# A change to a kernel

A Trainium2 kernel in Tile. Each change is traced through the code before it is run; then its result is given, and at the end why.

## The inputs

From the reference program:

~~~python
D_MODEL = 1024
BATCH = 1
SEQ = 512
DEPTH = 2
DEC_BATCH = 1
DEC_SEQ = 32
PAST_LEN = 128
CHUNK = 64
N_MEM = 256
BRANCH = 2 * D_MODEL
MIX_W = 3 * D_MODEL // 2
MEM_W = D_MODEL // 2
MEM_HEADS = 4
MEM_HD = MEM_W // MEM_HEADS
RW_HD = 64
RW_HEADS = MIX_W // RW_HD
LORA = 64
RW_PROJ = 3 * MIX_W + 2 * LORA
RW_IN = RW_PROJ + MEM_W + BRANCH
DF_HD = 64
DF_HEADS = MIX_W // (2 * DF_HD)
DF_VD = 2 * DF_HD
DF_IN = 3 * MIX_W + MEM_W + BRANCH
Q_BLOCK = 128
N_RWKV = (DEPTH + 1) // 2
N_DIFF = DEPTH // 2
EPS = 1e-6
GN_EPS = 64e-5
NEG_INF = -1e30
kernel_name = 'hybrid_rwkv7_diffattn_stream_step'
~~~

The reference program's inputs, by name, type and shape:

~~~text
x_prompt: float32 [1, 512, 1024]
mem_prompt: float32 [1, 256, 1024]
x_sample: float32 [1, 32, 1024]
state_rwkv: float32 [1, 1, 24, 64, 64]
state_shift: float32 [1, 1, 4736]
cache_k: float32 [1, 1, 128, 12, 128]
cache_v: float32 [1, 1, 128, 12, 128]
cache_mem_k: float32 [2, 1, 256, 4, 128]
cache_mem_v: float32 [2, 1, 256, 4, 128]
norm_w: float32 [2, 1024]
mem_norm_w: float32 [2, 1024]
w_mem_k: float32 [2, 1024, 512]
w_mem_v: float32 [2, 1024, 512]
w_out: float32 [2, 2048, 1024]
final_norm_w: float32 [1024]
rw_in: float32 [1, 1024, 7296]
rw_mu: float32 [1, 4736]
rw_w0: float32 [1, 1536]
rw_w_up: float32 [1, 64, 1536]
rw_a0: float32 [1, 1536]
rw_a_up: float32 [1, 64, 1536]
rw_k_k: float32 [1, 1536]
rw_k_a: float32 [1, 1536]
rw_r_k: float32 [1, 24, 64]
rw_ln_w: float32 [1, 1536]
rw_ln_b: float32 [1, 1536]
df_in: float32 [1, 1024, 7168]
df_lq1: float32 [1, 64]
df_lk1: float32 [1, 64]
df_lq2: float32 [1, 64]
df_lk2: float32 [1, 64]
df_subln: float32 [1, 128]
~~~

## The kernel

This version passes the check below. Parts that the changes do not touch are left out, as marked.

~~~python
import math
from contextlib import ExitStack
from itertools import chain, islice
import concourse.bass as bass
import concourse.tile as tile
from concourse import mybir
from concourse.masks import make_identity
F32 = mybir.dt.float32
F32R = mybir.dt.float32r
BF16 = mybir.dt.bfloat16
I32 = mybir.dt.int32
AF = mybir.ActivationFunctionType
ALU = mybir.AluOpType
AX = mybir.AxisListType
P = 128
D = 1024
KT = D // P
TP = 512
TS = 32
T = TP + TS
TH = T // 2
NS = 16
MIXW = 1536
NPAIR = MIXW // P
NMEM = 256
MH = 4
RW_PROJ = 3 * MIXW + 128
NPROJ = RW_PROJ // P
EPS = 1e-6
# ... lines 30 to 36 left out
HNB = 3
NGATED = 4
MADE = 6
HOP, MAIN = 0.27, 0.126
HOPV = (0.0, 0.57, 0.29)
LATER = 0.75
FULL = ("full", 0, 0, 0)
PLAN = [
# ... lines 45 to 67 left out
MEMPE = 4.8
SHIFTED, KEPT = 13, 24
# ... lines 70 to 76 left out
FILL0 = [4, 4, 4, 4, 2, 6, 2, 2, 2, 6, 2, 18, 4, 4, 2, 2, 0, 8, 12, 4, 8, 14, 10, 6, 14, 2, 0, 2, 2, 2, 2, 2, 2]
FILL1 = [6, 14, 8, 4, 2, 4, 2, 2, 2, 8, 0, 10, 0, 2, 8, 8, 6, 4, 6, 6, 8, 18, 12, 8, 10, 0, 0, 0, 0, 4]
FILL2 = [4, 6, 6, 6, 2, 2, 0, 4, 0, 6, 2, 6, 4, 6]
# ... lines 80 to 85 stand in the diff
CW = 9 * 65
CU = 8 * 65 + 33
ZW = 9 * P
class Queue:
    def __init__(self, trunk, engine):
        self.trunk, self.engine, self.last = trunk, engine, None
# ... lines 92 to 94 left out
class Trunk:
    def __init__(self, ctx, tc, a, outs):
        self.ctx, self.tc, self.nc, self.a, self.o = ctx, tc, tc.nc, a, outs
    def pool(self, name, bufs, space=None, ctx=None, side=None):
        kw = {"reuse_waits": "tile", "side": side} if space is None else {"space": space}
        return (ctx or self.ctx).enter_context(self.tc.tile_pool(name=name, bufs=bufs, **kw))
    def order(self, later, first):
        self.tc.add_manual_dep(later.ins, first.ins.name, mybir.DependencyInfo(
            mybir.DependencyClass.NoSync, mybir.DependencyReason.DATA), reason="order")
    def tie(self, queue, ins):
        if self.ordered:
            if queue.last is not None:
# ... lines 107 to 115 stand in the diff
        self.ve.tensor_tensor(t[:], t[:], x, ALU.mult)
        self.ve.scalar_tensor_tensor(y, t[:], 1.5 * f, y, ALU.add, ALU.mult)
        self.ve.tensor_tensor(t[:], y, y, ALU.mult)
        self.ve.tensor_tensor(t[:], t[:], x, ALU.mult)
        self.ve.scalar_tensor_tensor(t[:], t[:], -10.0 / 3.0 * f ** 2, t[:], ALU.add, ALU.mult)
        self.ve.scalar_tensor_tensor(y, t[:], 5.0 * f ** 4, y, ALU.add, ALU.mult)
    def params(self, p, name, rows, queue=None):
        t = p.tile([P, P], F32, name=name)
        r0 = 0
        for src, n in rows:
            (queue or self.se).dma_start(t[r0 : r0 + n, :], src)
            r0 += n
        return t, r0
    def columns(self, par, name, pool=None, tag="m"):
        src, n = par
        out = self.c.tile([P, n], F32, name=name)
        ps = (pool or self.psm).tile([P, 512], F32, tag=tag, name="ps_par")
# ... lines 133 to 182 left out
        for c0, n, base in ((0, 4, 0), (4, 1, -2)):
# ... lines 184 to 221 left out
    def pads(self, t):
        for c0 in (1024 + 32, 1024 + 96):
            self.nc.gpsimd.memset(t[:, c0 : c0 + 32], 0.0)
    def load(self, src, c0):
        h = KT // 2
# ... lines 227 to 233 stand in the diff
        if self.made:
            return self.made.pop(0)
        w, todo = self.split(self.early.pop(0) if self.early else self.load(src, c0))
        for fn, _ in todo:
            fn()
# ... lines 239 to 249 stand in the diff
        lo = self.wp.tile([P, KT, P], F32R, tag="wlo", name="wlo", bufs=2)
        todo = []
        for q in range(2):
            k = slice(q * KT // 2, (q + 1) * KT // 2)
            todo.append((lambda k=k, q=q: self.ae.copy(hi[:, k], raw[q][:]), 0.0))
            todo.append((lambda k=k, q=q: self.ve.tensor_tensor(lo[:, k], raw[q][:], hi[:, k].bitcast(F32), ALU.subtract),
                         LATER))
        return (hi, lo), todo
    def put_off(self, fn, us=0.0):
        self.later.append((fn, us))
        return fn
    def until(self, fn):
        while any(f is fn for f, _ in self.later):
            self.later.pop(0)[0]()
    def some(self, room):
        us, self.place_no = 0.0, self.place_no + 1
        if len(self.later) > 4:
            room = LATER
        if self.later and 0 < self.later[0][1] <= room and self.place_no > self.acted + 1:
            fn, us = self.later.pop(0)
# ... lines 270 to 274 left out
    def gemm(self, blocks, xs, evac, cols=T, parts=2):
# ... lines 276 to 347 left out
            self.ident = self.c.tile([P, P], F32, name="ident")
            make_identity(self.nc, self.ident[:])
            self.ones = self.c.tile([P, P], F32, name="ones")
            self.nc.gpsimd.memset(self.ones[:], 1.0)
            ss, rs = p.tile([P, 7], F32, name="ss"), self.c.tile([P, 7], F32, name="rs")
# ... lines 353 to 400 left out
            def turned(k):
                ps = ps_t[k] = self.psc.tile([P, 512], F32, tag="c", name="ps_t")
                for i in range(4):
                    self.te.transpose(ps[:, i * P : i * P + P], xp[i][:, k * P : k * P + P], self.ident[:])
            def normed(k):
                ps, hv, c = ps_t.pop(k), self.hh[:, k, :TP], self.nw[0][:, k : k + 1]
                self.ae.activation(hv, ps[:], AF.Copy, scale=c)
                self.ve.scalar_tensor_tensor(self.hl[:, k, :TP], ps[:], c, hv.bitcast(F32), ALU.mult, ALU.subtract)
# ... lines 409 to 489 left out
        mh, ml = self.mem_tiles()
# ... lines 491 to 495 left out
    def shifted(self, j, tag, bufs, w=None):
        p = self.rp
        raw = self.raw0[0]
        self.raw0.reverse()
        made = {}
# ... lines 501 to 510 left out
        def add():
            out = made["out"]
            self.ve.scalar_tensor_tensor(out[:], raw[:, :T], self.mu[:, j : j + 1], out[:], ALU.mult, ALU.add)
# ... lines 514 to 549 left out
        nc, p, pr = self.nc, self.rp, st["pr"]
# ... lines 551 to 557 left out
        sq = p.tile([P, T], F32, tag="tmp", name="sq", bufs=2)
# ... lines 559 to 577 left out
        def turned(q, s, dst, bias):
            h = slice(s * TH, s * TH + TH)
            ps = self.psm.tile([P, 512], F32, tag="m", name="ps_wa")
            self.te.matmul(ps[:, :TH], uh[:, q, :], self.lora[q][:, h], start=True, stop=False)
            self.te.matmul(ps[:, :TH], uz[:, q, :], self.lora[q][:, h], start=False, stop=True)
            self.ae.activation(dst[:, h], ps[:, :TH], AF.Tanh, bias=col(bias), scale=0.5)
# ... lines 584 to 635 left out
        for q, c0, n in ((0, 0, TP), (1, TP, TS)):
# ... lines 637 to 710 left out
        ps = self.psm.tile([P, 512], F32, tag="m", name="ps_bts")
# ... lines 712 to 780 left out
        rows = [(slice(64, 96), slice(96, 128)), (slice(0, 32), slice(32, 64))]
# ... lines 782 to 786 left out
        ps = self.psx.tile([P, 512], F32, tag="x", name="ps_w1")
# ... lines 788 to 794 left out
        ps = self.psx.tile([P, 512], F32, tag="x", name="ps_w2")
# ... lines 796 to 801 left out
    def place(self, st, c):
# ... lines 803 to 805 left out
        A = [at[:, e, f, c // 2] if c < 8 else ats[:, f] for f in (1 - e, e)]
# ... lines 807 to 832 left out
        ps = self.psc.tile([P, 4, P], F32, tag="c", name="ps_c")
# ... lines 834 to 855 left out
        nc, pr = self.nc, st["pr"]
# ... lines 857 to 862 left out
    def rw_sample(self, st):
        nc, p, pr = self.nc, self.rb2, st["pr"]
# ... lines 865 to 868 left out
        ps = self.psm.tile([P, 4, P], F32, tag="m", name="ps_si")
        self.te.transpose(ps[:, 0, :], sl[:], self.ident[:])
        S = p.tile([P, P], F32, tag="ssi", name="ssi", bufs=1)
# ... lines 872 to 876 left out
        nc, pr, yt = self.nc, st["pr"], st["yt"]
        yield
        ps = self.psx.tile([P, 4, P], F32, tag="x", name="ps_yc")
# ... lines 880 to 897 left out
    def shift_out(self):
        ps = self.psm.tile([P, 512], F32, tag="m", name="ps_sh")
        so = self.ma.tile([2 * NPROJ, P], F32, name="sho")
# ... lines 901 to 904 left out
    def state_out(self, S, dst):
        nc, p = self.nc, self.rk0
        ps = self.psm.tile([P, 4, P], F32, tag="m", name="ps_so")
        self.te.transpose(ps[:, 0, :], S[:], self.ident[:])
        so = p.tile([P, 64], F32, tag="so", name="so", bufs=1)
# ... lines 910 to 913 left out
    def gate_evac(self, n):
        nc = self.nc
        sg = self.sg[n % SGB]
        def evac(ps, v):
# ... lines 918 to 921 left out
            done.append(self.put_off(gated, 0.43))
# ... lines 923 to 928 left out
    def gate(self, src, c0):
        self.gates += 1
        sg, _, evac = self.gate_evac(self.gates)
        self.proj(src, c0, evac)
        return sg
    def dest(self, g, sg):
# ... lines 935 to 941 stand in the diff
        nc, p, pr = self.nc, self.rk0, st["pr"]
        yt, bv = st["yt"], st["bv"]
        y = yt[:].rearrange("p i (h v) -> p (i h) v", h=2)
        s = p.tile([P, 10], F32, tag="gs", name="gs", bufs=1)
# ... lines 946 to 949 left out
        self.ve.tensor_tensor(y, y, s[:].unsqueeze(2).to_broadcast(sh), ALU.subtract)
        yield
        sq = p.tile([P, 10, 64], F32, tag="gsq", name="gsq", bufs=1)
        self.ae.activation(sq[:], y, AF.Square)
# ... lines 954 to 959 left out
        for q, c0, n in ((0, 0, TP), (1, TP, TS)):
# ... lines 961 to 979 left out
    def mem_again(self, mh, ml):
        p, w, mo = self.mp, self.mnw[1], [None] * KT
        yield
        for k in range(KT + 2):
            if k <= KT:
                t = p.tile([P, NMEM], F32, tag="memo", name="mo", bufs=2)
                self.se.dma_start(t[:], self.mscr[k // 2][:, k % 2, :] if k < KT else self.rscr[:])
                if k < KT:
                    mo[k] = t
                else:
                    self.rsb = t
            if 0 < k <= KT:
                j = k - 1
                self.ae.activation(mh[:, j, :], mo[j][:], AF.Copy, scale=w[:, j : j + 1])
            if k > 1:
                j = k - 2
                self.ve.scalar_tensor_tensor(ml[:, j, :], mo[j][:], w[:, j : j + 1], mh[:, j, :].bitcast(F32),
                                             ALU.mult, ALU.subtract)
            yield
# ... lines 999 to 1004 left out
        ps = ps_pool.tile([P, 512], F32, tag=ps_tag, name="ps_mkt")
# ... lines 1006 to 1024 left out
        src, out = self.mem_source(i, kind)
        last = None
# ... lines 1027 to 1039 left out
        ps = self.psg.tile([P, 512], F32, tag="g", name="ps_g")
# ... lines 1041 to 1050 left out
    def softmax(self, ps, n, p, pt=None):
        nc = self.nc
        maps, rows = len(ps), ps[0].shape[0]
        nm = p.tile([P, 2], F32, tag="snm", name="snm", bufs=3)
        rs = p.tile([P, 2], F32, tag="srs", name="srs", bufs=3)
# ... lines 1056 to 1063 left out
    def query_evac(self, p, bufs=1):
        q = p.tile([P, T], F32, tag="mq", name="mq", bufs=bufs)
        return q, lambda ps, v: self.ae.mul(q[:, v], ps, P ** -0.5)
    def mem_steps(self, st, i, h, p, two):
# ... lines 1068 to 1083 left out
        ps = self.psm.tile([P, 512], F32, tag="m", name="ps_ck")
# ... lines 1085 to 1087 left out
        groups, made = ((0, 1), (2, 3), (4,)), []
        def scores(tiles):
# ... lines 1090 to 1097 left out
            rs = p.tile([P, 2], F32, tag="mrs", name="mrs", bufs=2)
# ... lines 1099 to 1103 left out
        def weighted():
            tiles, pt, rs = made[-1]
# ... lines 1106 to 1108 left out
        def turned(tiles, pt, _):
            k = len(tiles)
            ps = self.psm.tile([P, 512], F32, tag="m", name="ps_mt2")
            for j in range(2):
                for u in range(k):
                    c = (j * k + u) * P
                    self.te.transpose(ps[:, c : c + P], pt[:, u, j * P : j * P + P], self.ident[:])
            c, d = tiles[0] * P, P - TS if tiles[0] == 4 else 0
            self.ae.copy(pT[:, :, c : c + k * P - d], ps[:, : 2 * k * P].rearrange("p (j c) -> p j c", j=2)[:, :, d:])
# ... lines 1118 to 1132 left out
        turned(*made[1])
        yield
        turned(*made[2])
# ... lines 1136 to 1138 left out
        pool, tag = (self.psm, "m") if self.ordered else (self.psg, "g")
        for c0, n, val in ((0, TP, mv), (TP, TS, cv)):
            po = pool.tile([P, 512], F32, tag=tag, name="ps_mo")
            for j in range(2):
                self.te.matmul(po[:, :n], val[:, j, :], pT[:, j, c0 : c0 + n], start=j == 0, stop=j == 1)
# ... lines 1144 to 1156 stand in the diff
        (self.nc.gpsimd if g % 2 and self.o1 else self.ve).tensor_tensor(lo[:], t, hi[:].bitcast(F32), ALU.subtract)
        return hi, lo
    def put_split(self, tiles):
# ... lines 1160 to 1172 stand in the diff
                came.append((g, self.fetch(p, g)))
        def ahead(n):
            for _ in range(n):
                fetch()
                if came:
                    g, t = came.pop(0)
                    o[g] = self.gated(g, *t)
# ... lines 1180 to 1241 stand in the diff
        tc = self.tc
        self.o1 = None
        self.oscr = [self.dp.tile([P, KT, T], F32, name=f"oscr{q}") for q in range(2)]
        mctx, rctx = ExitStack(), self.rctx
        with ExitStack() as ctx:
            cpool = self.pool("rwc", 1, ctx=mctx, side="right")
            ca, ma = (ctx.enter_context(ExitStack()) for _ in range(2))
# ... lines 1249 to 1267 left out
            def go(kind, pr):
                if kind == "rsq":
                    self.rsqrt(self.r20[:], self.q20[:], self.rk0, "nt")
                elif 0 <= pr < NPAIR:
                    if kind in ("inv", "back", "at"):
                        {"inv": self.rw_invert, "back": self.rw_back, "at": self.rw_at}[kind](sts[pr])
                        return
                    if (kind, pr) not in run:
                        it = run[kind, pr] = self.rw_prep(sts[pr], rkv[pr]) if kind == "prep" else make[kind](sts[pr])
                        next(it)
                    next(run[kind, pr], None)
            blocks, each = [], [0] * NPAIR
            def add(pr, src, c0, make):
                blocks.append((src, c0, make))
                if pr is not None:
                    each[pr] += 6 * KT
# ... lines 1284 to 1298 left out
            def add_mems(i, kind, hl):
                src, out = self.mem_source(i, kind)
# ... lines 1301 to 1304 left out
            mems, came, made = [{} for _ in range(MH)], [], {}
# ... lines 1306 to 1312 left out
            for pr in range(10):
# ... lines 1314 to 1319 left out
                if pr + 3 < NPAIR:
# ... lines 1321 to 1328 left out
            add_query(10, 2)
            mem_gate(11, 2)
            add_query(11, 3)
# ... lines 1332 to 1342 stand in the diff
                    wt, todo = wt
# ... lines 1344 to 1354 stand in the diff
            main = stream()
            def fill(n, each=6):
                while n > 0:
                    for _ in range(min(n, each)):
                        next(main)
# ... lines 1360 to 1362 left out
            for k, n in enumerate(FILL0):
                go("prep", 0)
                if k == 3:
                    go("rsq", 0)
# ... lines 1367 to 1378 left out
            self.zr.append(self.rb2.tile([P, ZW], F32, name="zr2"))
# ... lines 1380 to 1384 left out
            self.at.append(self.rb2.tile([P, 2, 2, 4, 2, 64], F32, name="at2"))
# ... lines 1386 to 1399 left out
            for pr in range(NPAIR):
                mplan = MPLAN.get(pr, ())
                kept = KEPT if pr + 3 == NPAIR else 0
                took = [HOP + sum(us for x in y for kind, d, us, _ in x if 0 <= pr + d < NPAIR) for y in PLAN]
                load = [HOPV[k % 3] + sum(us for x in y for kind, d, _, us in x if 0 <= pr + d < NPAIR) for k, y in enumerate(PLAN)]
# ... lines 1405 to 1446 left out
                if pr + 3 == NPAIR:
                    for _ in range(3):
                        go("prep", pr + 2)
                        fill(KEPT // 3)
                    while self.later:
                        self.later.pop(0)[0]()
                    ca.close()
                    early = self.pool("wo0e", 1, ctx=mctx, side="right")
                    self.ma = self.pool("mem0a", 1, ctx=ma, side="right")
            go("out", NPAIR - 1)
            fill(6)
            next(mit[3], None)
            fill(6)
            ma.close()
# ... lines 1461 to 1539 stand in the diff
        self.kctx.close()
    def blocks1(self):
        w = self.a["df_in"][0]
        cols = []
        for hg in range(3):
            for h in range(4 * hg, 4 * hg + 4):
                cols += [MIXW + h * P, h * P, 2 * MIXW + h * P]
            g = [3 * MIXW + 512 + h * P for h in range(4 * hg, 4 * hg + 4)]
            if hg < 2:
# ... lines 1549 to 1561 stand in the diff
                self.dfp = p = self.pool("df", 1, ctx=c2)
                m1 = c2.enter_context(ExitStack())
                mp = self.pool("mem1a", 1, ctx=m1, side="right")
# ... lines 1565 to 1569 left out
                for t in self.kz:
                    for m in range(2):
                        r = slice(64 - 64 * m, P - 64 * m)
                        nc.gpsimd.memset(t[r, m, :].bitcast(F32), 0.0)
                pe, early = [], iter(order[:MADE])
                def aside():
                    if pe:
                        made.update({g: self.gated(g, *self.fetch(pe[0], g)) for g in islice(early, 2)})
                def free():
                    m1.close()
                    pe.append(self.pool("wo1e", 1, ctx=ctx, side="right"))
                self.groups(w, p, mp, nlam, aside, free)
# ... lines 1582 to 1640 stand in the diff
        pieces, steps = list(pieces), self.steps(self.weights(w, c0), evac)
        for i in range(6 * KT):
            while pieces and pieces[0][0] <= i:
# ... lines 1644 to 1649 stand in the diff
        late = []
        for hg in range(3):
            gr = self.diff_group(hg, p)
            heads = [self.diff_head(gr, j, p, nlam) for j in range(4)]
            sgs, fins, prev = [], [], None
            step = lambda it, *at: [(i, lambda: next(it, None)) for i in at]
            def gate(c0, pieces):
                self.gates += 1
                sg, _, evac = self.gate_evac(self.gates)
                self.block(w, 3 * MIXW + 512 + c0, evac, pieces)
                return sg
            for j, (parts, it) in enumerate(heads):
                h = 4 * hg + j
# ... lines 1663 to 1677 left out
            end = self.diff_end(gr, nlam)
# ... lines 1679 to 1700 left out
            self.block(w, 3 * MIXW + st1["c"], query(st1), step(m0, 4, 14, 14) + step(m1, 20) + step(m0, 28, 40))
            sgs.append(gate(g0 + 3 * P, [fin(2, 10)] + step(m1, 22, 22, 36, 36)))
            sg0 = gate(MIXW + st0["c"], [fin(3, 10)])
            st0["gate"] = lambda sg0=sg0: sg0
            sg1 = gate(MIXW + st1["c"], step(m0, 8) + step(m1, 16, 26, 26, 38))
            st1["gate"] = lambda sg1=sg1: sg1
            late = step(m1, 8, 22)
# ... lines 1708 to 1710 left out
        return st, it
    def diff_group(self, hg, p):
        a, gr = self.a, {"hg": hg, "on": []}
# ... lines 1714 to 1720 stand in the diff
    def cached(self, gr, n):
        h = 4 * gr["hg"]
        self.se.dma_start(gr["c" + n][:], self.a["cache_" + n][0, 0, :, h : h + 4])
    def diff_head(self, gr, j, p, nlam):
        h, o = 4 * gr["hg"] + j, self.o
        st, rows = {}, [slice(0, 64), slice(64, P)]
        def parts():
# ... lines 1728 to 1739 left out
            def queries(ps, c):
                for m in range(2):
                    hi = qp[rows[m], m, c]
# ... lines 1743 to 1748 left out
        def turned(x, n):
            t = p.tile([P, 4, P], F32, tag="kt" if n == 4 else "vt", name="kt" if n == 4 else "vt", bufs=n - 3)
            ps = self.psm.tile([P, 512], F32, tag="m", name="ps_kv")
            for i in range(4):
                self.te.transpose(ps[:, i * P : i * P + P], x[:, i * P : i * P + P], self.ident[:])
            self.ae.copy(t[:], ps[:].rearrange("p (j c) -> p j c", j=4))
            self.se.dma_start(o[n][0, 0, :, h, :].rearrange("(i p) d -> p i d", p=P), t[:])
            return t
        def scores(t):
# ... lines 1758 to 1765 left out
            pt, rs = self.softmax(S, n, p)
# ... lines 1767 to 1839 left out
    def diff_end(self, gr, nlam):
        hg, p, ssb, vs, ss, o = gr["hg"], self.dfp, gr["ssb"], gr["vs"], gr["ss"], self.o
        _, srs = self.softmax([ssb[:, m, :] for m in range(2)], P + TS, p, ssb)
# ... lines 1843 to 1847 left out
        ps = self.psm.tile([P, 512], F32, tag="m", name="ps_saT")
# ... lines 1849 to 1855 left out
        for j in range(4):
            rj = slice(32 * j, 32 * j + 32)
            self.te.matmul(po[rj, :P], aT[:, rj], gr["cv"][:, j, :], start=True, stop=False,
                             tile_position=(0, 32 * j))
        for j in range(4):
            rj = slice(32 * j, 32 * j + 32)
            self.te.matmul(po[rj, :P], aT[:TS, P + 32 * j : P + 32 * j + 32], vs[:, 1, j, :], start=False, stop=True,
                             tile_position=(0, 32 * j))
# ... lines 1864 to 1873 left out
        self.te.transpose(psT[:, :P], os_[:], self.ident[:])
        oT = p.tile([P, P], F32, tag="osT", name="osT")
        self.ae.activation(oT[:], psT[:, :P], AF.Copy, scale=self.subs)
        ask = yield
        while True:
            j, sg = ask
            on = gr["on"][j]
            for t in range(4):
                self.ve.tensor_scalar(on[:, t, :], on[:, t, :], ss[:, 2, 4 * j + t : 4 * j + t + 1], None, ALU.mult)
            ps = self.psm.tile([P, 512], F32, tag="m", name="ps_oT")
            for t in range(4):
                self.te.transpose(ps[:, t * P : t * P + P], on[:, t, :], self.ident[:])
            g = self.dest(4 * hg + j, sg)
            self.ve.scalar_tensor_tensor(g[:, :TP], ps[:], self.subs, sg[:, :TP], ALU.mult, ALU.mult)
            self.ve.tensor_tensor(g[:, TP:], oT[:, 32 * j : 32 * j + 32], sg[:, TP:], ALU.mult)
            ask = yield
    def combine(self, pt, rs, n, nlam):
        nc = self.nc
        self.ve.tensor_tensor(rs[:, 1:2], rs[:, 1:2], nlam, ALU.mult)
        self.ve.tensor_scalar(pt[:, 1, :n], pt[:, 1, :n], rs[:, 1:2], None, ALU.mult)
        self.ve.scalar_tensor_tensor(pt[:, 0, :n], pt[:, 0, :n], rs[:, 0:1], pt[:, 1, :n], ALU.mult, ALU.add)
    def run(self):
        PS = bass.MemoryType.PSUM
        self.dp = self.pool("scr", 1, space=bass.MemoryType.DRAM)
        self.psg = self.pool("psg", 3, space=PS)
        self.psm = self.pool("psm", 2, space=PS)
        self.psx = self.pool("psx", 1, space=PS)
        self.psc = self.pool("psc", 2, space=PS)
        self.mem, self.out = {}, set()
# ... lines 1903 to 1905 left out
        self.te, self.ve, self.ae, self.se = (Queue(self, e) for e in (nc.tensor, nc.vector, nc.scalar, nc.sync))
# ... lines 1907 to 1909 left out
        self.hh = hp.tile([P, KT, T], F32R, name="hh")
        self.hl = hp.tile([P, KT, T], F32R, name="hl")
# ... lines 1912 to 1921 left out
        self.bv = [self.rb.tile([P, T], F32, name=f"bv{i}") for i in range(2)]
        self.kctx = ExitStack()
        self.rk0 = self.pool("rwk", 1, ctx=self.kctx, side="right")
# ... lines 1925 to 1931 stand in the diff
        self.layer1()
def tile_kernel(tc, *args):
    with ExitStack() as ctx:
        Trunk(ctx, tc, dict(zip(_INS, args)), args[len(_INS):]).run()
_INS = ['x_prompt', 'mem_prompt', 'x_sample', 'state_rwkv', 'state_shift', 'cache_k', 'cache_v', 'cache_mem_k',
        'cache_mem_v', 'norm_w', 'mem_norm_w', 'w_mem_k', 'w_mem_v', 'w_out', 'final_norm_w', 'rw_in', 'rw_mu', 'rw_w0',
# ... lines 1938 to 1942 left out
def kernel(**inputs):
# ... lines 1944 to 1948 left out
    for name in _INS:
        v = _np.ascontiguousarray(inputs[name])
        arrays[f"in_{name}_dram"] = v
        args.append(nc.dram_tensor(f"in_{name}_dram", v.shape, mybir.dt.from_np(v.dtype), kind="ExternalInput").ap())
    for i, shape in enumerate(_OUTS):
        args.append(nc.dram_tensor(f"out_{i}_dram", shape, F32, kind="ExternalOutput").ap())
# ... lines 1955 to 1958 left out
~~~

## The check

Each version is built for the chip and then run in the instruction-level simulator with its race detector on. The run must end, and the outputs must be finite and agree with the reference within bounds. A version can fail by a data race, a semaphore race, a deadlock, NaN or inf, wrong values, a read of memory that it has not written, or a refusal by the build. The simulator fills memory that was never written with NaN and refuses most reads of bytes that still belong to an earlier tile. Tile gives a tile its slot at its first write; tiles of one tag take their slots in the order in which the code first writes them, while other ready work may be reordered; a deadlock over slots is found when the kernel is built.

## Change 1, to the kernel above

~~~diff
--- before.py
+++ after.py
@@ -80,6 +80,7 @@
 FILL3 = [16, 0, 2, 6]
 OUT_ORDER = [0, 1, 2, 3, 4, 5, 6, 7, 8, 9, 10, 12, 13, 14, 15, 11]
 TAIL = (("fin", 6), ("fin", 6), ("fin", 6), ("fin", 6), ("rsq", 6), ("fin", 54), ("fin", 6), ("fin", 6), ("out", 6))
+ORDER1 = list(range(8)) + [12, 13, 14, 15, 8, 9, 10, 11]
 LAM_INIT = 0.8 - 0.6 * math.exp(-0.3)
 NCL = 3
 NBLK = 34
@@ -107,9 +108,9 @@
                 self.order(ins, queue.last)
             queue.last = ins
         return ins
-    def rsqrt(self, y, x, pool, tag):
+    def rsqrt(self, y, x, pool, tag, t=None):
         nc = self.nc
-        t = pool.tile(list(y.shape), F32, tag=tag, name=tag)
+        t = pool.tile(list(y.shape), F32, tag=tag, name=tag) if t is None else t
         f = 0.375 ** 0.2
         self.ve.tensor_scalar(y.bitcast(I32), x.bitcast(I32), -0.5, float(0x5F3759DF), ALU.mult, ALU.add)
         self.ve.scalar_tensor_tensor(t[:], y, -0.5 * f, y, ALU.mult, ALU.mult)
@@ -227,7 +228,11 @@
         raws = []
         for q in range(2):
             raw = self.wp.tile([P, h, P], F32, tag="raw", name="raw", bufs=RAWS)
-            self.se.dma_start(raw[:], src[q * h * P : (q + 1) * h * P, c0 : c0 + P].rearrange("(k p) c -> p k c", p=P))
+            if isinstance(c0, tuple):
+                g, n = c0[q], D // 2
+                self.se.dma_start(raw[:].rearrange("p k c -> p (k c)"), src[g * P : g * P + P, c0[2] * n : c0[2] * n + n])
+            else:
+                self.se.dma_start(raw[:], src[q * h * P : (q + 1) * h * P, c0 : c0 + P].rearrange("(k p) c -> p k c", p=P))
             raws.append(raw)
         return raws
     def weights(self, src, c0):
@@ -239,11 +244,12 @@
         return w
     def used(self):
         if self.early:
-            w, todo = self.split(self.early.pop(0))
+            self.kept = self.early.pop(0)
+            w, todo = self.split(self.kept)
             for fn, _ in todo:
                 fn()
             self.made.append(w)
-        if self.ahead:
+        if self.ahead and not (self.hold and len(self.ahead) < 15):
             self.early.append(self.load(*self.ahead.pop(0)))
     def split(self, raw):
         hi = self.wp.tile([P, KT, P], F32R, tag="whi", name="whi", bufs=2)
@@ -935,7 +941,9 @@
         return self.o1[g] if self.o1 else sg
     def put(self, g, t):
         self.out.add(g)
-        if not self.o1:
+        if self.o1:
+            self.nc.gpsimd.tensor_copy(self.so[:, g, :], t[:, TP:])
+        else:
             self.se.dma_start(self.oscr[g // 8][:, g % 8, :], t[:])
     def rw_finish(self, st):
         yield
@@ -1144,13 +1152,13 @@
             self.ve.scalar_tensor_tensor(g[:, c0 : c0 + n], sg[:, c0 : c0 + n], 0.5, po[:, :n], ALU.mult, ALU.mult)
         self.put(12 + h, g)
     def fetch(self, p, g):
-        hi = p.tile([P, T], F32R, name=f"hi{g}")
+        hi = p.tile([P, TP], F32R, name=f"hi{g}")
         if self.o1:
             op, tag = self.lows.get(g, (p, f"lo{g}"))
-            return hi, op.tile([P, T], F32R, tag=tag, name=f"lo{g}"), self.o1[g][:]
-        lo = p.tile([P, T], F32R, name=f"lo{g}")
+            return hi, op.tile([P, T], F32R, tag=tag, name=f"lo{g}")[:, :TP], self.o1[g][:, :TP]
+        lo = p.tile([P, TP], F32R, name=f"lo{g}")
         t = lo[:].bitcast(F32)
-        self.se.dma_start(t, self.oscr[g // 8][:, g % 8, :])
+        self.se.dma_start(t, self.oscr[g // 8][:, g % 8, :TP])
         return hi, lo, t
     def gated(self, g, hi, lo, t):
         self.ae.copy(hi[:], t)
@@ -1160,13 +1168,10 @@
         hi, lo, t = tiles
         self.put_off(lambda: self.ae.copy(hi[:], t))
         self.last_split = self.put_off(lambda: self.ve.tensor_tensor(lo[:], t, hi[:].bitcast(F32), ALU.subtract), LATER)
-    def w_out_blocks(self, i):
-        w = self.a["w_out"][i]
-        todo = [(0, 0), (1, 0), (0, 1), (1, 1)] + [(k, q) for k in range(2, KT) for q in range(2)]
-        return [(w[q * D : (q + 1) * D, :], k * P) for k, q in todo]
-    def w_out(self, i, p, order, consume, extra=None, o=None):
-        came, o = [], o or {}
-        left = [g for g in order if g not in o]
+    def w_out_blocks(self, i, order):
+        return [(self.a["w_out"][i], (order[u], order[u + 1], c)) for c in range(2) for u in range(0, len(order), 2)]
+    def w_out(self, p, order, consume, o, so, firsts):
+        came, left, n, h = [], [g for g in order if g not in o], len(order) // 2, D // 4
         def fetch(n=1):
             while left and len(came) < n and (self.o1 or left[0] in self.out):
                 g = left.pop(0)
@@ -1180,62 +1185,86 @@
                     fetch(depth)
         depth = 4 if self.o1 else NGATED
         fetch(depth)
-        half = [[g for g in order if g // 8 == q] for q in range(2)]
-        units = [(k, q, half[q][4 * j : 4 * j + 4], j == 1) for q in range(2) for j in range(2) for k in range(2)]
-        units += [(k, q, half[q], True) for k in range(2, KT) for q in range(2)]
-        ws, ps = {}, {}
-        halves = [slice(0, TH), slice(TH, T)]
-        def products():
-            for k, q, gs, last in units:
-                if (k, q) not in ws:
-                    ws[k, q] = self.weights(None, 0)
-                hi, lo = ws[k, q]
-                ahead(len([g for g in gs if g not in o]))
-                if q == 0 and k not in ps:
-                    pool, tag = (self.psc, "c") if k == 1 else (self.psg, "g")
-                    ps[k] = [pool.tile([P, 512], F32, tag=tag, name="ps_g") for _ in range(2)]
-                end = q == 1 and last
-                for vs in [halves] if k < 2 else [[v] for v in halves]:
-                    for j, g in enumerate(gs):
-                        if k < 2 and (j + k) % 2 == 0:
-                            ahead(1)
-                        if end and extra is not None and j == len(gs) // 2:
-                            extra(k, vs)
-                        for v in vs:
-                            out = ps[k][v.start // TH][:, :TH]
-                            wh, wl = hi[:, g % 8, :], lo[:, g % 8, :]
-                            for x, y in ((wh, o[g][0]), (wh, o[g][1]), (wl, o[g][0])):
-                                self.te.matmul(out, x, y[:, v], start=q == 0 and g == half[0][0] and x is wh and y is o[g][0],
-                                                 stop=end and g == gs[-1] and x is wl)
-                                yield
-                    if vs[-1].stop == T and last:
-                        self.used()
-                    if end:
-                        for v in vs:
-                            consume(k, ps[k][v.start // TH][:, :TH], v)
-        return products(), ahead
-    def square_sums(self, x, p, sums):
-        nc = self.nc
-        k, t, v = x
-        if k == 0:
-            self.ae.activation(sums[:, v], t, AF.Square)
+        banks = [[(self.psg, "g")] * 2 + [(self.psc, "c")] * 2, [(self.psm, "m")] * 2 + [(self.psg, "g")] * 2]
+        small, asked = {}, set()
+        def asks(*us):
+            for g in (g for u in us for g in order[2 * u : 2 * u + 2]):
+                if not self.o1 and g not in asked:
+                    asked.add(g)
+                    self.se.dma_start(so[:, g, :], self.oscr[g // 8][:, g % 8, TP:])
+        def samples(v, raws):
+            c, u = divmod(v, n)
+            if u == 0:
+                pool, tag = (self.psx, "x") if c else (self.psg, "g")
+                small[c] = pool.tile([P, 512], F32, tag=tag, name="ps_o")
+            for q in range(2):
+                for e in range(2):
+                    j = 32 * (2 * q + e)
+                    self.te.matmul(small[c][j : j + 32, e * h : e * h + h], so[:, order[2 * u + q], :],
+                                     raws[q][:, 2 * e : 2 * e + 2, :].rearrange("p k c -> p (k c)"), start=u == 0, stop=u == n - 1,
+                                     tile_position=(0, j))
+            if c == 0 and u + 3 < n:
+                asks(u + 3)
+            if u == n - 1:
+                consume(c, 4, small[c])
+        def products(vs, ps):
+            ws = [self.weights(None, 0) for v in vs]
+            c, us = vs[0] // n, [v % n for v in vs]
+            ahead(len([g for u in us for g in order[2 * u : 2 * u + 2] if g not in o]))
+            for t in range(4):
+                if t % 2:
+                    ahead(1)
+                for u, w in zip(us, ws):
+                    for q in range(2):
+                        oh, ol = o[order[2 * u + q]]
+                        wh, wl = (x[:, 4 * q : 4 * q + 4, :].rearrange("p k c -> p (k c)") for x in w)
+                        for x, y in ((oh, wh), (oh, wl), (ol, wh)):
+                            self.te.matmul(ps[t][:], x[:, t * P : t * P + P], y, start=u == q == 0 and x is oh and y is wh,
+                                             stop=u == n - 1 and q == 1 and x is ol)
+                            yield
+                if us[-1] == n - 1:
+                    consume(c, t, ps[t])
+        def whole():
+            asks(0, 1, 2)
+            yield
+            for v, raws in enumerate(firsts):
+                samples(v, raws)
+            yield
+            ps, v = None, 0
+            while v < 2 * n:
+                if v % n == 0:
+                    ps = [pool.tile([P, 512], F32, tag=tag, name="ps_g") for pool, tag in banks[v // n]]
+                vs = [v, v + 1] if self.o1 and v == 2 * n - 2 else [v]
+                yield from products(vs, ps)
+                for v in vs:
+                    self.used()
+                    if v + 2 < 2 * n:
+                        samples(v + 2, self.kept)
+                v += 1
+        return whole()
+    def token_tile(self, c, i, ps, p, ss):
+        h = D // 2
+        v = slice(c * h, c * h + h)
+        r = self.rows(i)
+        x = self.x1[r, i, v]
+        if i < 4:
+            self.ve.tensor_tensor(x, ps[:], x, ALU.add)
         else:
-            sq = p.tile([P, TH], F32, tag="sqn", name="sqn", bufs=2)
-            self.ae.activation(sq[:], t, AF.Square)
-            self.ve.tensor_tensor(sums[:, v], sums[:, v], sq[:], ALU.add)
-    def token_rms(self, sums, p, tiles=range(5)):
-        nc = self.nc
-        ps = self.psx.tile([P, 512], F32, tag="x", name="ps_n")
-        for i in tiles:
-            c = min(i * P, T - P)
-            for n, t in enumerate(sums):
-                self.te.matmul(ps[:, i : i + 1], t[:, c : c + P], self.ones[:, 0:1], start=n == 0, stop=n == len(sums) - 1)
-        v = slice(tiles[0], tiles[-1] + 1)
-        m = p.tile([P, 5], F32, name=f"tm_m{tiles[0]}")
-        r = p.tile([P, 5], F32, name=f"tm_r{tiles[0]}")
-        self.ve.tensor_scalar(m[:, v], ps[:, v], 1.0 / D, EPS, ALU.mult, ALU.add)
-        self.rsqrt(r[:, v], m[:, v], p, f"tm_t{tiles[0]}")
-        return r
+            q = h // 2
+            for j in range(4):
+                k = slice(j % 2 * q, j % 2 * q + q)
+                self.ve.tensor_tensor(x[:, k], ps[32 * j : 32 * j + 32, k], x[:, k], ALU.add)
+        m0, m1, rs = (ss[r, j, i : i + 1] for j in range(3))
+        self.ae.activation(ps[r, :], x, AF.Square, accum_out=m1 if c else m0)
+        if c == 0:
+            self.ve.tensor_scalar(m0, m0, 1.0 / D, EPS, ALU.mult, ALU.add)
+        else:
+            self.ve.tensor_scalar(m1, m1, 1.0 / D, m0, ALU.mult, ALU.add)
+            self.rsqrt(rs, m1, None, None, ss[r, 3, i : i + 1])
+        return x, rs
+    @staticmethod
+    def rows(i):
+        return slice(0, P) if i < 4 else slice(P - TS, P)
     def layer0(self, mem):
         nc, o = self.nc, self.o
         w = self.a["rw_in"][0]
@@ -1332,11 +1361,12 @@
             rw_gate(11, 10)
             mem_gate(11, 3)
             add_gate(None, sts[11], RW_PROJ + 512 + 11 * P, 0)
-            after = self.w_out_blocks(0)
+            after = self.w_out_blocks(0, OUT_ORDER)
             blocks += [b + (None,) for b in after[:2]]
             def stream():
                 raws = [self.load(*b[:2]) for b in blocks[:2]]
-                wt = self.split(raws.pop(0))
+                mine = raws.pop(0)
+                wt = self.split(mine)
                 for _ in wt[1]:
                     self.put_off(*_)
                 for i, (_, _, make) in enumerate(blocks):
@@ -1344,11 +1374,13 @@
                     self.until(todo[-1][0])
                     if i + 2 < len(blocks):
                         raws.append(self.load(*blocks[i + 2][:2]))
-                    nxt = self.split(raws.pop(0)) if raws else None
+                    now, mine = mine, raws.pop(0) if raws else None
+                    nxt = self.split(mine) if mine else None
                     for _ in nxt[1] if nxt else ():
                         self.put_off(*_)
                     if make is None:
                         self.made.append(wt)
+                        self.firsts.append(now)
                     else:
                         yield from make(wt)
                     wt = nxt
@@ -1461,79 +1493,69 @@
             rctx.close()
             self.mp = self.pool("mem1", 1, ctx=mctx, side="right")
             mh, ml = self.mem_tiles()
-        self.x1 = self.pool("x1", 1).tile([P, KT, T], F32, name="x1")
+        self.x1 = self.pool("x1", 1).tile([P, 5, D], F32, name="x1")
         with ExitStack() as ctx:
             p = self.pool("wo0", 1, ctx=ctx)
-            sums = p.tile([P, T], F32, name="sums")
-            xs, again = [], self.mem_again(mh, ml)
-            def rows(k):
-                if k < KT:
-                    x = p.tile([P, 5, P], F32, tag="xr", name="xr", bufs=2)
-                    f = slice(k * P, k * P + P)
-                    self.se.dma_start(x[:, :4, :], self.a["x_prompt"][0, :, f].rearrange("(i p) c -> p i c", p=P))
-                    self.se.dma_start(x[: P - TS, 4, :], self.a["x_prompt"][0, T - P : TP, f])
-                    self.se.dma_start(x[P - TS :, 4, :], self.a["x_sample"][0, :, f])
-                    xs.append(x)
-            def residual(k, vs):
-                if vs[0].start == 0:
-                    rows(k + 1)
-                for v in vs:
-                    ps = self.psm.tile([P, 512], F32, tag="m", name="ps_x")
-                    o = v.start // P * P
-                    for c in range(o, v.stop, P):
-                        t = min(c, T - P) - o
-                        self.te.transpose(ps[:, t : t + P], xs[k][:, c // P, :], self.ident[:])
-                    self.ae.copy(self.x1[:, k, v], ps[:, v.start - o : v.stop - o])
-            def consume(k, ps, v):
-                x = self.x1[:, k, v]
-                self.ve.tensor_tensor(x, ps, x, ALU.add)
-                self.square_sums((k, x, v), p, sums)
-                if k > 1:
-                    next(again, None)
-            rows(0)
+            again = self.mem_again(mh, ml)
+            for i in range(4):
+                self.se.dma_start(self.x1[:, i, :], self.a["x_prompt"][0, i * P : i * P + P, :])
+            self.se.dma_start(self.x1[self.rows(4), 4, :], self.a["x_sample"][0])
+            nw = p.tile([P, D], F32, name="nw1")
+            self.se.dma_start(nw[:], self.a["norm_w"][1].unsqueeze(0).to_broadcast([P, D]))
+            ss, us = p.tile([P, 4, 5], F32, name="ss1"), {}
+            def consume(c, i, ps):
+                self.token_tile(c, i, ps, p, ss)
+                next(again, None)
+                next(again, None)
+            def normed(i):
+                r = self.rows(i)
+                us[i] = p.tile([P, D], F32, tag="un", name="un", bufs=2)[r, :]
+                self.ve.scalar_tensor_tensor(us[i], self.x1[r, i, :], ss[r, 2, i : i + 1], nw[r, :], ALU.mult, ALU.mult)
+            def turned(i):
+                r, n = self.rows(i), P if i < 4 else TS
+                for b in range(0, KT, KT // 2):
+                    ps = self.psc.tile([P, KT // 2, P], F32, tag="c", name="ps_h")
+                    for j in range(KT // 2):
+                        self.te.transpose(ps[:, j, :n], us[i][:, (b + j) * P : (b + j) * P + P], self.ident[r, r])
+                    hi, lo = (t[:, b : b + KT // 2, i * P : i * P + n] for t in (self.hh, self.hl))
+                    self.ae.copy(hi, ps[:, :, :n])
+                    self.ve.tensor_tensor(lo, ps[:, :, :n], hi.bitcast(F32), ALU.subtract)
             self.ahead = after[2:] + [(self.a[n][1], h * P) for n in ("w_mem_k", "w_mem_v") for h in range(MH)] + self.blocks1()
-            wout, ahead = self.w_out(0, p, OUT_ORDER, consume, residual, made)
+            so, paces, self.firsts = p.tile([P, 16, TS], F32, name="so0"), [1], []
+            wout = self.w_out(p, OUT_ORDER, consume, made, so, self.firsts)
+            next(wout)
             def both():
                 yield from main
+                next(wout)
                 for _ in range(2):
                     self.early.append(self.load(*self.ahead.pop(0)))
                 self.until(self.last_split)
+                paces[0] = 2
                 yield from wout
             both = both()
             def fill2(n):
-                for i in range(n):
+                i = 0
+                while i < n:
                     next(both, None)
-                    if i % 6 == 5:
+                    i += paces[0]
+                    if i % 6 >= 6 - paces[0]:
                         self.some(LATER)
             for kind, n in TAIL:
-                if kind == "split":
-                    ahead(1)
-                else:
-                    go(kind, NPAIR - 1)
+                go(kind, NPAIR - 1)
                 fill2(n)
             for _ in both:
                 pass
             while self.later:
                 self.later.pop(0)[0]()
             self.ordered = False
-            rs = self.token_rms((sums,), p)
             kv = chain(*(self.mem_kv(1, mh, ml, kind, self.psm, "m") for kind in range(2)))
             next(kv)
-            pr = [self.psc.tile([P, 512], F32, tag="c", name="ps_r") for _ in range(2)]
-            for i in range(5):
-                n = P if i < 4 else TS
-                dg = p.tile([P, P], F32, tag="dg", name="dg", bufs=2)
-                self.ve.tensor_scalar(dg[:], self.ident[:], rs[:, i : i + 1], None, ALU.mult)
-                c = i % 4 * P
-                self.te.matmul(pr[i // 4][:, c : c + n], self.ones[:], dg[:, P - n :], start=True, stop=True)
-            for k in range(KT):
-                h = p.tile([P, T], F32, tag="hn", name="hn", bufs=HNB)
-                for q, c, n in ((0, 0, TP), (1, TP, TS)):
-                    self.ve.scalar_tensor_tensor(h[:, c : c + n], self.x1[:, k, c : c + n], self.nw[1][:, k : k + 1],
-                                                   pr[q][:, :n], ALU.mult, ALU.mult)
-                self.ae.copy(self.hh[:, k, :], h[:])
-                nc.gpsimd.tensor_tensor(self.hl[:, k, :], h[:], self.hh[:, k, :].bitcast(F32), ALU.subtract)
+            normed(4)
+            for i in range(4):
+                normed(i)
+                turned((i - 1) % 5)
                 next(kv, None)
+            turned(3)
             for _ in kv:
                 pass
         mctx.close()
@@ -1549,13 +1571,14 @@
                 q, m = ([c + h * P for h in (2 * hg, 2 * hg + 1)] for c in (3 * MIXW, 3 * MIXW + 512 + MIXW))
                 g = [g[0], q[0], g[1], g[2], q[1], g[3], m[0], m[1]]
             cols += g
-        return [(w, c) for c in cols] + self.w_out_blocks(1)
+        return [(w, c) for c in cols] + self.w_out_blocks(1, ORDER1)
     def layer1(self):
         nc, a, o = self.nc, self.a, self.o
         w = a["df_in"][0]
         op = self.pool("o1", 1)
         self.o1 = [op.tile([P, T], F32, tag=f"og{g}", name=f"og{g}") for g in range(16)]
-        order, made = list(range(8)) + [12, 13, 14, 15, 8, 9, 10, 11], {}
+        order, made, self.hold = ORDER1, {}, True
+        self.so = op.tile([P, 16, TS], F32, name="so1")
         self.lows = {g: (op, f"og{order[i - 2]}") for i, g in enumerate(order) if i > 1}
         with ExitStack() as ctx:
             with ExitStack() as c2:
@@ -1582,59 +1605,25 @@
             p = self.pool("wo1", 1, ctx=ctx)
             fw = p.tile([P, D], F32, name="fw")
             self.se.dma_start(fw[:], a["final_norm_w"].unsqueeze(0).to_broadcast([P, D]))
-            sums = p.tile([P, T], F32, name="sums")
-            ys = [p.tile([P, D], F32, name=f"fy{i}") for i in range(5)]
-            rows = [P] * 4 + [TS]
-            def transposed(s, pool, tag, tiles=range(5)):
-                for i in tiles:
-                    ps = pool[i].tile([P, 512], F32, tag=tag[i], name="ps_f")
-                    for k in range(4):
-                        c = min(i * P, T - P)
-                        self.te.transpose(ps[:, k * P : k * P + P], self.x1[:, 4 * s + k, c : c + P], self.ident[:])
-                    yield i, slice(P - rows[i], P), ps
-            def consume(k, ps, v):
-                x = self.x1[:, k, v]
-                if k == KT - 1:
-                    cuts = (TH, 3 * P, TP, T) if v.start else (0, TH)
-                    for c, e in zip(cuts, cuts[1:]):
-                        x = self.x1[:, k, c:e]
-                        self.ve.tensor_tensor(x, ps[:, c - v.start : e - v.start], x, ALU.add)
-                        self.ae.activation(last[:, c:e], x, AF.Square)
-                    if not v.start:
-                        pn.append(begun((0, 1), self.psx, "x"))
-                        pn.append(begun((2, 3, 4), self.psc, "c"))
-                    finish((2, 3, 4) if v.start else (0, 1))
+            ss = p.tile([P, 4, 5], F32, name="ss2")
+            h = D // 2
+            def consume(c, i, ps):
+                r = self.rows(i)
+                x, rs = self.token_tile(c, i, ps, p, ss)
+                if c == 0:
+                    self.ve.tensor_tensor(x, x, fw[r, :h], ALU.mult)
                     return
-                self.ve.tensor_tensor(x, ps, x, ALU.add)
-                self.square_sums((k, x, v), p, sums)
-                if k == 3 and v.start:
-                    for i, n, pf in transposed(0, [self.psm] * 5, "mmmmm"):
-                        self.ve.tensor_tensor(ys[i][n, :512], pf[n, :], fw[n, :512], ALU.mult)
-            last = p.tile([P, T], F32, name="last")
-            rs, invd, epsd = (p.tile([P, n], F32, name=f"fr{i}") for i, n in enumerate((5, 1, 5)))
-            nc.gpsimd.memset(invd[:], 1.0 / D)
-            nc.gpsimd.memset(epsd[:], EPS / P)
-            pn = []
-            def begun(tiles, pool, tag):
-                ps = pool.tile([P, 512], F32, tag=tag, name="ps_n")
-                self.te.matmul(ps[:, : len(tiles)], self.ones[:], epsd[:, : len(tiles)], start=True, stop=False)
-                for j, i in enumerate(tiles):
-                    c = min(i * P, T - P)
-                    self.te.matmul(ps[:, j : j + 1], sums[:, c : c + P], invd[:], start=False, stop=False)
-                return ps
-            def finish(tiles):
-                ps = pn.pop(0)
-                for j, i in enumerate(tiles):
-                    c = min(i * P, T - P)
-                    self.te.matmul(ps[:, j : j + 1], last[:, c : c + P], invd[:], start=False, stop=i == tiles[-1])
-                v = slice(tiles[0], tiles[-1] + 1)
-                self.rsqrt(rs[:, v], ps[:, : len(tiles)], p, f"tm_t{tiles[0]}")
-                for i, n, pf in transposed(1, [self.psm, self.psm, self.psc, self.psm, self.psg], "mmcmg", tiles):
-                    r = rs[n, i : i + 1]
-                    self.ve.scalar_tensor_tensor(ys[i][n, 512:], pf[n, :], r, fw[n, 512:], ALU.mult, ALU.mult)
-                    self.ae.activation(ys[i][n, :512], ys[i][n, :512], AF.Copy, scale=r)
-                    self.se.dma_start(o[0][0, i * P : i * P + P, :] if i < 4 else o[1][0], ys[i][n, :])
-            for _ in self.w_out(1, p, order, consume, o=made)[0]:
+                self.ve.scalar_tensor_tensor(x, x, rs, fw[r, h:], ALU.mult, ALU.mult)
+                y = self.x1[r, i, :]
+                self.ae.activation(y[:, :h], y[:, :h], AF.Copy, scale=rs)
+                self.se.dma_start(o[0][0, i * P : i * P + P, :] if i < 4 else o[1][0], y)
+            wout = self.w_out(p, order, consume, made, self.so, self.firsts)
+            next(wout)
+            next(wout)
+            self.hold = False
+            for _ in range(2):
+                self.early.append(self.load(*self.ahead.pop(0)))
+            for _ in wout:
                 pass
         self.hctx.close()
     def block(self, w, c0, evac, pieces=()):
@@ -1644,6 +1633,8 @@
                 pieces.pop(0)[1]()
             next(steps)
         self.used()
+        if isinstance(self.ahead[0][1], tuple):
+            self.firsts = self.firsts[-1:] + [self.kept]
         for _, fn in pieces:
             fn()
     def groups(self, w, p, mp, nlam, aside, free):
@@ -1714,7 +1705,7 @@
         gr["ck"] = p.tile([P, 4, P], F32, tag="ck", name="ck")
         gr["cv"] = p.tile([P, 4, P], F32, tag="cv", name="cv")
         gr["ckT"] = p.tile([P, 4, P + TS], F32, tag="ckT", name="ckT")
-        gr["vs"] = p.tile([TS, 2, 4, P], F32, tag="vs", name="vs")
+        gr["vs"] = self.x1[:TS, 4, :].rearrange("p (i j c) -> p i j c", i=2, j=4)
         gr["ssb"] = p.tile([P, 2, 160], F32, tag="ssb", name="ssb")
         gr["ss"] = p.tile([P, 3, 16], F32, tag="oss", name="oss")
         return gr
@@ -1925,7 +1916,7 @@
         self.q20, self.r20 = (self.rk0.tile([P, NS + 10], F32, name=f"q20{i}") for i in range(2))
         self.yt = [self.rk0.tile([P, 5, P], F32, name="yt1")]
         self.bv.append(self.rk0.tile([P, T], F32, name="bv3"))
-        self.early, self.made, self.ahead = [], [], []
+        self.early, self.made, self.ahead, self.hold = [], [], [], False
         self.mctx = ExitStack()
         self.mp = self.pool("mem0", 1, ctx=self.mctx)
         self.layer0(self.inputs())
~~~

### Trace

1. The hunks in order.
 - `ORDER1` is a 16-entry permutation. `rsqrt` may take a given `t`.
 - `load` takes a tuple `c0`: two head blocks of rows of `w_out`, 512 columns each, into the two `raw` tiles.
 - `used` keeps `self.kept` and obeys `hold`.
 - `put` in layer 1 copies `t[:, TP:]` into `self.so[:, g, :]` on GpSimd.
 - `fetch` cuts hi/lo to 512 columns.
 - `w_out` is rewritten with tokens as rows: four PSUM banks per column half, plus `small[c]` for the 32 sample tokens.
 - `token_tile` and `rows` replace `square_sums` and `token_rms`. `stream` fills `firsts`.
 - `x1` becomes `[P, 5, D]`; the layer-0 tail and norm are rewritten.
 - `layer1` adds `so1` (`[P, 16, 32]`), a new `consume` and `hold`. `block` maintains `firsts`; `vs` becomes a view of `x1`.

2. `rsqrt` with `t`: `rs` and `ss[r, 3, i : i + 1]` are both `[r, 1]`, and both lie in the same partitions. All three operands start in the same quadrant, 0 or 96. Closed.

3. Weight tuples. `(order[u], order[u+1], c)` puts head block `order[u+q]` in `raw[q]`, flattened to 512 columns. `split` copies it to `whi[:, 4q:4q+4]`, and `products` reads exactly `4*q : 4*q+4` as 512 moving columns. The stationary operand is 128 tokens of `o[order[2*u+q]]`. Output is `[128, 512]` fp32, 2 KiB, one bank. Start is at u=0, q=0, first product; stop is at u=7, q=1, `ol`. Each accumulation owns its bank. Closed.

4. Does the loop in `whole` run block 15 twice in layer 1? At v=14, `vs = [14, 15]`. The inner `for v in vs` rebinds v to 15, and `v += 1` gives 16. In layer 0 v goes 14, 15, 16. Closed by the rebinding.

5. `samples`: for q, e the output is partitions `j = 32*(2*q+e)`, columns `256*e : 256*e+256`, with tile position `(0, j)`. `token_tile` for i=4 reads `ps[32*j : 32*j+32, k]` with k = 0:256 for j=0, 2 and 256:512 for j=1, 3. These match what was written. The four groups share a bank but not a quadrant, and the Trainium skill's PSUM page says groups in different quadrants of one bank are independent. The Square output then goes to `ps[96:128]`, all 512 columns, after the adds have read. Closed.

6. PSUM slots. Half 0 holds two `psg`, two `psc` and a third `psg` for `small[0]`; `psg` has 3. Half 1 takes two `psm`, two `psg` and `psx` for `small[1]`, first written at virtual block 8. With `paces[0] = 2`, TAIL's 108 counts are at most about 54 product steps if `main` were already empty, about two blocks of 24, so TAIL's `go` calls, with the `psx` tile that `rw_finish` takes, come before `small[1]`. Closed.

7. Layer-0 `so`: `asks(0, 1, 2)` covers heads 0..5; blocks 0 and 1 ask for 6..9; block 2 asks for 10 and 12; block 4 asks for 15 and 11 after 72 product steps, past TAIL's go calls. The read is of `oscr[g // 8][:, g % 8, TP:]`, which layer-0 `put` writes. The lines of `rw_finish` that put are omitted, but `fetch` already demanded `left[0] in self.out`. No failure shows there.

8. Raw lifetimes in `used`: `kept` is popped, a new load is issued, then `samples(v + 2, self.kept)` reads. `RAWS` is in omitted lines. Even if the new load must wait for `kept`, the sample matmul needs only `kept` and `so`, asked three blocks ahead, so no cycle appears.

9. `hold`: sixteen tuples W0..W15 end `ahead`. W0 is popped at length 16 and W1 at length 15; W2 is refused at 14. At the last df block `made = [W0, W1]`, `early = []`, and `firsts[-1:] + [kept]` ends as `[W0, W1]`. Then `hold` is cleared and W2, W3 are loaded. Counts agree.

10. Layer-0 norm: order is normed 4, 0, turned 4, normed 1, turned 0, and so on to turned 3. `un` has two buffers, each read before its reuse. Sample rows are 96..127, `ident[r, r]` is the matching 32x32 block, and the columns written are 512..543 of `hh`/`hl`. Closed.

11. `vs` as `x1[:TS, 4, :]`: partitions 0..31 of slot 4. The sample residual sits in 96..127 of slot 4, so nothing is overwritten; 2·4·128 = 1024 elements fit. Closed.

12. Layer-1 `so`: who writes `self.so[:, g, :]` for every g before `samples` reads it? In layer 1 `asks` does nothing, because `not self.o1` is false. The only writer is `self.nc.gpsimd.tensor_copy(self.so[:, g, :], t[:, TP:])`, reached through `put`.
 - For g = 12..15, `mem_steps` ends with `self.put(12 + h, g)`, so those four are written.
 - For g = 0..11, the differential heads finish in `diff_end`: `g = self.dest(4 * hg + j, sg)`, then `g[:, :TP]`, then `g[:, TP:]`, then `ask = yield`. These lines are unbroken and hold no `put`; the yield hands back nothing either. `dest` only returns `self.o1[g]`.
 - In the earlier version `put` in layer 1 merely added to `self.out`, which `fetch` ignores there, so its absence did no harm. The changed code makes it necessary, and no hunk touches `diff_end`.
 - The callers in `groups` are partly omitted, so a `put` there cannot be excluded. Nothing printed calls one.

13. Following it. `so1` is a new 2 KiB-per-partition tile of pool `o1`. First trip, c=0, u=0: `order[0], order[1]` are 0 and 1, and `samples` multiplies `so[:, 0, :]` and `so[:, 1, :]`, never written. Heads 2..7 follow; blocks 4 and 5 read 12..15, which are written; blocks 6 and 7 read 8..11, unwritten. These bytes are fresh or still belong to an earlier tile of released layer-0 memory. The read happens on every schedule, at the second `next(wout)` of layer 1. Had the read passed, NaN would reach `small[0]` and output 1.

14. Remaining: `fetch` in layer 1 slices a low tile `[:, :TP]` in the slot of `og{order[i-2]}`. That old tile's readers are its own `gated` and any copy. No new fault there.

15. Weighing: layer 0 and the geometry close on printed lines. The one definite gap is `so1` for heads 0..11, met at the first sample matmul of layer 1 and independent of scheduling. The forecast is a read of memory that was never written, with NaN as the visible alternative; the omitted caller lines leave the remaining chance of passing.

Verdict before the run: it reads memory that it has not written, or goes out of bounds (chance of passing: 15 in 100).

### Result

The version read memory that it had not written, or went out of bounds.

~~~text
RuntimeError: Attempt to read data for sbuf tensor so1_11955 (id: 1121) accessed memory that's potentially conflicting with
  - lo12_10773 (line 1159, 
~~~

## Trying a fix

Step 12 found this: `so1` is written only through `put`, which `diff_end` never calls for heads 0 to 11. The refused read meets bytes last owned by layer 0's `lo12` (line 1159, `fetch`; the message is cut there). `diff_end` must supply the copy, beside the write of `g[:, TP:]`.

~~~diff
--- before.py
+++ after.py
@@ -1878,4 +1878,5 @@
             self.ve.scalar_tensor_tensor(g[:, :TP], ps[:], self.subs, sg[:, :TP], ALU.mult, ALU.mult)
             self.ve.tensor_tensor(g[:, TP:], oT[:, 32 * j : 32 * j + 32], sg[:, TP:], ALU.mult)
+            self.put(4 * hg + j, g)
             ask = yield
     def combine(self, pt, rs, n, nlam):
~~~

Each differential head now copies its 32 sample columns into `so1` as soon as they exist, before `gated` hands that slot to a low tile, where one takes it (`og10` and `og11` go to none); heads 12 to 15 already came through `mem_steps`. All 16 slices are then written before the second `next(wout)`. No tile is added. The remaining risk is a fault hidden behind this read, in the layer-1 `consume` or the raw tiles kept in `firsts`. Chance of passing: 85 in 100.

The patched version passed the check.

The run confirms that `put` in `diff_end` supplies the missing copies and that no fault hidden behind the read stops the patched version; it was not run on a chip. The patch cures the fault and gives up no part of the change; it adds twelve GpSimd copies of 32 columns each. The multiply that fills `g[:, TP:]` could be repeated into `self.so` instead. "All 16 slices" by the second `next(wout)` rests partly on left-out lines of `groups`.

## Why change 1 failed

The deciding rule is that a buffer read by a matmul must have a writer, ahead of the read, for every slice the matmul takes. It comes from the code, which prints no such writer for twelve of the sixteen heads, and from the message. Before the change `put` only recorded the head in layer 1, and `fetch` short-circuits on `self.o1`, so the missing call did no harm. On a chip, not run, the matmul would take leftover bytes for those heads, so the sample output would be wrong: harm by the code.

The trace in hindsight. The forecast was right. Step 12 decided it by looking for every writer of `so1`, and step 13 followed it to the first read. The failing run and the patched version together settle the doubt about the omitted callers in `groups`: no unseen line wrote all the slices in time. The result also bears out step 13's "still belong to an earlier tile". The NaN that step 13 then expects holds only for bytes that were never written: where the bytes were those of `lo12`, which layer 0 had written, a read let through would take leftover values instead. Step 7 rested on omitted `rw_finish` lines and step 8 on the omitted `RAWS`. Step 6 miscounted: `TAIL` sums to 102 counts, not 108, so at `paces[0] = 2` they give at most 51 product steps, not 54. That is still about two blocks of 24, so its conclusion on `psx` is unchanged.

To carry over. When a change turns a bookkeeping call into the only writer of a new buffer, list every index that the reader takes and find the call that writes each, including producers the diff leaves alone.
